# A change to a kernel

A Trainium2 kernel in Tile for eight cores. Each change is traced through the code before it is run; then its result is given, and at the end why.

## The reference

~~~python
import math
import jax, jax.numpy as jnp
from jax import lax
import numpy as np
D_MODEL = 1024
BATCH = 1
SEQ = 1024
DEPTH = 2
N_A = max(1, DEPTH // 2)
N_B = DEPTH - N_A
D_RNN = 1280
RNN_BLOCKS = 10
RNN_BW = D_RNN // RNN_BLOCKS
CONV_WIDTH = 4
LRU_C = 8.0
N_HEADS = 8
QK_NOPE = 128
QK_ROPE = 64
V_DIM = 128
KV_RANK = 256
Q_RANK = 384
ROPE_THETA = 10000.0
Q_BLOCK = 128
ATTN_SCALE = (QK_NOPE + QK_ROPE) ** -0.5
EPS = 1e-6
kernel_name = "yoco_rglru_mla_hybrid"
def rms_norm(x, g):
    xf = x.astype(jnp.float32)
    y = xf * lax.rsqrt(jnp.mean(xf * xf, axis=-1, keepdims=True) + EPS)
    return (y * g.astype(jnp.float32)).astype(x.dtype)
def rope_tables(seq_len):
    pos = jnp.arange(seq_len, dtype=jnp.float32)
    inv = ROPE_THETA ** (-jnp.arange(0, QK_ROPE, 2, dtype=jnp.float32) / QK_ROPE)
    ang = pos[:, None] * inv[None, :]
    return jnp.cos(ang), jnp.sin(ang)
def apply_rope(x, cos, sin):
    xf = x.astype(jnp.float32)
    x1, x2 = jnp.split(xf, 2, axis=-1)
    out = jnp.concatenate([x1 * cos - x2 * sin, x2 * cos + x1 * sin], axis=-1)
    return out.astype(x.dtype)
def causal_depthwise_conv(x, w, b):
    c = x.shape[-1]
    y = lax.conv_general_dilated(
        x, w[:, None, :].astype(x.dtype), window_strides=(1,),
        padding=[(CONV_WIDTH - 1, 0)], dimension_numbers=("NWC", "WIO", "NWC"),
        feature_group_count=c)
    return y + b
def _lin_combine(left, right):
    a1, b1 = left
    a2, b2 = right
    return a1 * a2, a2 * b1 + b2
def rglru_layer(x, norm_g, w_in, conv_w, conv_b, w_rg, b_rg, w_ig, b_ig, lam, w_out):
    bsz, seq, _ = x.shape
    h = rms_norm(x, norm_g)
    u = h @ w_in
    xb, gate = u[..., :D_RNN], u[..., D_RNN:]
    xb = causal_depthwise_conv(xb, conv_w, conv_b)
    xblk = xb.reshape(bsz, seq, RNN_BLOCKS, RNN_BW)
    r = jax.nn.sigmoid(jnp.einsum("bsnc,ncd->bsnd", xblk, w_rg).reshape(bsz, seq, D_RNN) + b_rg)
    i = jax.nn.sigmoid(jnp.einsum("bsnc,ncd->bsnd", xblk, w_ig).reshape(bsz, seq, D_RNN) + b_ig)
    log_a = -LRU_C * r.astype(jnp.float32) * jax.nn.softplus(-lam.astype(jnp.float32))
    a = jnp.exp(log_a)
    bterm = jnp.sqrt(-jnp.expm1(2.0 * log_a)) * (i * xb).astype(jnp.float32)
    _, hs = lax.associative_scan(_lin_combine, (a, bterm), axis=1)
    y = hs.astype(x.dtype) * jax.nn.silu(gate)
    return y @ w_out
def mla_shared_kv(x_stream, norm_kv, w_dkv, kv_norm, w_uk, w_uv, cos, sin):
    h = rms_norm(x_stream, norm_kv)
    ckr = h @ w_dkv
    c_kv = rms_norm(ckr[..., :KV_RANK], kv_norm)
    k_rope = apply_rope(ckr[..., KV_RANK:], cos[None], sin[None])
    k_nope = jnp.einsum("bsc,chd->bshd", c_kv, w_uk)
    v = jnp.einsum("bsc,chd->bshd", c_kv, w_uv)
    return k_nope, k_rope, v
def causal_block_attention(q_nope, q_rope, k_nope, k_rope, v):
    bsz, seq, nh, _ = q_nope.shape
    nb = seq // Q_BLOCK
    qn = q_nope.reshape(bsz, nb, Q_BLOCK, nh, QK_NOPE).transpose(1, 0, 2, 3, 4)
    qr = q_rope.reshape(bsz, nb, Q_BLOCK, nh, QK_ROPE).transpose(1, 0, 2, 3, 4)
    kpos = jnp.arange(seq)
    def one_block(args):
        qn_b, qr_b, bi = args
        s = jnp.einsum("bqhd,bkhd->bhqk", qn_b, k_nope, preferred_element_type=jnp.float32)
        s = s + jnp.einsum("bqhr,bkr->bhqk", qr_b, k_rope, preferred_element_type=jnp.float32)
        s = s * ATTN_SCALE
        qpos = bi * Q_BLOCK + jnp.arange(Q_BLOCK)
        mask = kpos[None, :] <= qpos[:, None]
        s = jnp.where(mask[None, None], s, -jnp.inf)
        p = jax.nn.softmax(s, axis=-1)
        return jnp.einsum("bhqk,bkhd->bqhd", p.astype(v.dtype), v)
    o = lax.map(one_block, (qn, qr, jnp.arange(nb)))
    return o.transpose(1, 0, 2, 3, 4).reshape(bsz, seq, nh, V_DIM)
def mla_layer(x, norm_g, w_in, q_norm, w_uq, w_out, k_nope, k_rope, v, cos, sin):
    bsz, seq, _ = x.shape
    h = rms_norm(x, norm_g)
    u = h @ w_in
    c_q = rms_norm(u[..., :Q_RANK], q_norm)
    gate = u[..., Q_RANK:]
    q = jnp.einsum("bsc,chd->bshd", c_q, w_uq)
    q_nope = q[..., :QK_NOPE]
    q_rope = apply_rope(q[..., QK_NOPE:], cos[None, :, None], sin[None, :, None])
    o = causal_block_attention(q_nope, q_rope, k_nope, k_rope, v)
    y = o.reshape(bsz, seq, N_HEADS * V_DIM) * jax.nn.silu(gate)
    return y @ w_out
def setup_float32(seed: int = 0) -> dict:
    key = jax.random.key(0)
    ks = jax.random.split(key, 24)
    f32 = jnp.float32
    nrm = lambda k, shape, fan_in: jax.random.normal(k, shape, f32) * (fan_in ** -0.5)
    gain = lambda k, shape: 1.0 + 0.02 * jax.random.normal(k, shape, f32)
    small = lambda k, shape: 0.01 * jax.random.normal(k, shape, f32)
    u = jax.random.uniform(ks[8], (N_A, D_RNN), f32, 0.9, 0.999)
    a0 = u ** (1.0 / LRU_C)
    lam = jnp.log(a0) - jnp.log1p(-a0)
    return {
        "x": jax.random.normal(ks[0], (BATCH, SEQ, D_MODEL), f32),
        "norm_a": gain(ks[1], (N_A, D_MODEL)),
        "w_in_a": nrm(ks[2], (N_A, D_MODEL, 2 * D_RNN), D_MODEL),
        "conv_w": nrm(ks[3], (N_A, CONV_WIDTH, D_RNN), CONV_WIDTH),
        "conv_b": small(ks[4], (N_A, D_RNN)),
        "w_rg": nrm(ks[5], (N_A, RNN_BLOCKS, RNN_BW, RNN_BW), RNN_BW),
        "b_rg": small(ks[6], (N_A, D_RNN)),
        "w_ig": nrm(ks[7], (N_A, RNN_BLOCKS, RNN_BW, RNN_BW), RNN_BW),
        "b_ig": small(ks[9], (N_A, D_RNN)),
        "lru_lambda": lam,
        "w_out_a": nrm(ks[10], (N_A, D_RNN, D_MODEL), D_RNN),
        "norm_kv": gain(ks[11], (D_MODEL,)),
        "w_dkv": nrm(ks[12], (D_MODEL, KV_RANK + QK_ROPE), D_MODEL),
        "kv_norm": gain(ks[13], (KV_RANK,)),
        "w_uk": nrm(ks[14], (KV_RANK, N_HEADS, QK_NOPE), KV_RANK),
        "w_uv": nrm(ks[15], (KV_RANK, N_HEADS, V_DIM), KV_RANK),
        "norm_b": gain(ks[16], (N_B, D_MODEL)),
        "w_in_b": nrm(ks[17], (N_B, D_MODEL, Q_RANK + N_HEADS * V_DIM), D_MODEL),
        "q_norm": gain(ks[18], (N_B, Q_RANK)),
        "w_uq": nrm(ks[19], (N_B, Q_RANK, N_HEADS, QK_NOPE + QK_ROPE), Q_RANK),
        "w_out_b": nrm(ks[20], (N_B, N_HEADS * V_DIM, D_MODEL), N_HEADS * V_DIM),
        "final_norm": gain(ks[21], (D_MODEL,)),
    }
def reference_float32(x, norm_a, w_in_a, conv_w, conv_b, w_rg, b_rg, w_ig, b_ig, lru_lambda, w_out_a,
              norm_kv, w_dkv, kv_norm, w_uk, w_uv,
              norm_b, w_in_b, q_norm, w_uq, w_out_b, final_norm):
    seq = x.shape[1]
    cos, sin = rope_tables(seq)
    k_nope = k_rope = v = None
    for layer in range(DEPTH):
        if layer < N_A:
            x = x + rglru_layer(x, norm_a[layer], w_in_a[layer], conv_w[layer], conv_b[layer],
                                w_rg[layer], b_rg[layer], w_ig[layer], b_ig[layer],
                                lru_lambda[layer], w_out_a[layer])
        else:
            if layer == N_A:
                k_nope, k_rope, v = mla_shared_kv(x, norm_kv, w_dkv, kv_norm, w_uk, w_uv, cos, sin)
            j = layer - N_A
            x = x + mla_layer(x, norm_b[j], w_in_b[j], q_norm[j], w_uq[j], w_out_b[j],
                              k_nope, k_rope, v, cos, sin)
    return rms_norm(x, final_norm)
_drawn_inputs = setup_float32
def setup_float32(seed=0):
    import zlib
    import numpy as np
    out = dict(_drawn_inputs(seed))
    spreads = {}
    factors = {'norm_a': 5.453,
     'b_rg': 8.0,
     'b_ig': 8.0,
     'norm_kv': 8.0,
     'kv_norm': 8.0,
     'norm_b': 8.0,
     'q_norm': 8.0,
     'final_norm': 2.748}
    for name, (base, spread) in spreads.items():
        noise = np.random.default_rng([zlib.crc32(name.encode()), seed]).standard_normal(out[name].shape)
        drawn = base * np.exp(spread * noise) if base else spread * noise
        out[name] = __import__('jax').numpy.asarray(drawn.astype(out[name].dtype))
    for name, factor in factors.items():
        out[name] = (out[name] * factor).astype(out[name].dtype)
    return out
def setup_inputs():
    return {k: jnp.asarray(v).astype(jnp.bfloat16) for k, v in setup_float32(0).items()}
def reference(**inputs):
    out = reference_float32(**{k: v.astype(jnp.float32) for k, v in inputs.items()})
    return jax.tree.map(lambda v: v.astype(jnp.bfloat16), out)
~~~

## The kernel

This version passes the check below. Parts that the changes do not touch are left out, as marked.

~~~python
import numpy as np
from concourse import mybir, bass
import concourse.tile as tile
from concourse import replica_groups as rg
ACT = mybir.ActivationFunctionType
OP = mybir.AluOpType
AX = mybir.AxisListType
BF = mybir.dt.bfloat16
F32 = mybir.dt.float32
F16 = mybir.dt.float16
G8 = [list(range(8))]
ALL = ("core_a", "core_b", "hbm")
S = 1024
D = 1024
R = 1280
EPS = 1e-6
SCALE = (128 + 64) ** -0.5
# ... lines 18 to 48 left out
def _peer(arm, rank):
    base = arm.logical - arm.logical % 8
    phys = rg.logical_to_physical_core_id(base + rank, 0)
    ca = rg.CoreAddress.from_physical(phys)
    return ca.pnc, ca.rid, rg.get_dma_mask_from_physical(arm.pa.phys, phys)
def _engines(mask):
    return bin(mask).count("1")
def kernel(tc, ins, outs):
# ... lines 57 to 61 left out
    V, A, P, T, SY = nc.vector, nc.scalar, nc.gpsimd, nc.tensor, nc.sync
    E = mybir.EngineType
    with tc.sbuf_pool(name="sb", bufs=1) as sb:
        la_cm = tc.sbuf_pool(name="la", bufs=1)
        la = la_cm.__enter__()
        pa_cm = tc.psum_pool(name="pa", bufs=8)
        pp = pa_cm.__enter__()
        def bank(name, shape=(128, 512), dt=F32):
            return pp.tile(list(shape), dt, name=name, tag="bank")
        pid = SY.partition_id()
        vpid = V.partition_id()
        ppid = P.partition_id()
        pown0 = (ppid % 2) * 128
        own0 = (vpid % 2) * 128
        oth0 = 128 - own0
        xo = la.tile([128, 2, D], BF, name="xo")
        for a in range(2):
            SY.dma_start(out=xo[:, a, :], in_=ins["x"][0, bass.ds((pid // 2) * 256 + 128 * a, 128), :])
        xh = la.tile([3, D], BF, name="xh")
        SY.dma_start(out=xh[:], in_=ins["x"][0, bass.ds((((pid // 2) + 3) % 4) * 256 + 253, 3), :])
        pct = sb.tile([128, 137], F32, name="pct")
        SY.dma_start(out=pct[:], in_=pc_d[bass.ds(pid, 1), :, :].rearrange("a p f -> (a p) f"))
        lamr = la.tile([5, 128], BF, name="lamr")
        A.dma_start(out=lamr[:], in_=ins["lru_lambda"][0].rearrange("(t p) -> t p", p=128))
        ident = sb.tile([128, 128], F16, name="ident")
        A.dma_start(out=ident[:], in_=id_d[:, :])
# ... lines 88 to 93 left out
        rows = {}
# ... lines 95 to 122 left out
        SY.dma_start(out=wrg[:], in_=ins["w_rg"][0].rearrange("n c d -> c n d"))
        SY.dma_start(out=wig[:], in_=ins["w_ig"][0].rearrange("n c d -> c n d"))
        load_win(640, 1280, 1280)
        woa = sb.tile([128, 5, D], BF, name="woa")
        SY.dma_start(out=woa[:], in_=ins["w_out_a"][0].rearrange("(k p) n -> p k n", p=128))
        wdkv = la.tile([128, 8, 320], BF, name="wdkv")
        SY.dma_start(out=wdkv[:], in_=ins["w_dkv"][:, :].rearrange("(k p) n -> p k n", p=128))
        wib = sb.tile([128, 8, 1408], BF, name="wib")
        SY.dma_start(out=wib[:, :, 0:384], in_=ins["w_in_b"][0, :, 0:384].rearrange("(k p) n -> p k n", p=128))
        wuk = sb.tile([128, 2, 128], BF, name="wuk")
        SY.dma_start(out=wuk[:], in_=ins["w_uk"][:, 0, :].rearrange("(k p) n -> p k n", p=128))
        wuv = sb.tile([128, 2, 128], BF, name="wuv")
        SY.dma_start(out=wuv[:], in_=ins["w_uv"][:, 0, :].rearrange("(k p) n -> p k n", p=128))
        wuq = sb.tile([128, 3, 256], BF, name="wuq")
        uq = ins["w_uq"][0, :, 0, :].rearrange("(k p) n -> p k n", p=128)
        SY.dma_start(out=wuq[:, :, 0:192], in_=uq)
        SY.dma_start(out=wuq[:, :, 192:224], in_=uq[:, :, 160:192])
        SY.dma_start(out=wuq[:, :, 224:256], in_=uq[:, :, 128:160])
        def load_wib(c0, c1):
            SY.dma_start(out=wib[:, :, c0:c1], in_=ins["w_in_b"][0, :, c0:c1].rearrange("(k p) n -> p k n", p=128))
        load_wib(384, 640)
        identb = sb.tile([128, 128], BF, name="identb")
        mhalf = sb.tile([128, 2], F32, name="mhalf")
        V.memset(mhalf[:], -0.5)
        def powm(out, ms, eps=EPS):
            n, p = out.shape[1], out.shape[0]
            if eps:
                P.tensor_scalar(ms, ms, eps, None, op0=OP.add)
            P.tensor_tensor(out, ms, mhalf[0:p, 0:n], op=OP.pow)
        ms_cm = tc.manual_schedule(engines={E.Activation, E.PE, E.DVE, E.Pool, E.SP})
# ... lines 153 to 159 stand in the diff
        def spin(n, w=512):
            pw0 = bank("pw0")
            for k in range(n):
                T.matmul(pw0[:, 0:w], lhsT=ones[:, 0:128], rhs=ones[:, 0:w], start=True, stop=True)
        spin(5)
        plam = bank("plam", (128, 8), BF)
# ... lines 166 to 185 stand in the diff
            a, b = rows[nm]
            return prm[:, a:b]
        spin(5)
        ppar = bank("ppar", (128, 64), BF)
        T.transpose(ppar[:], par[:], identb[0:64, 0:64])
        spin(2)
# ... lines 192 to 205 stand in the diff
        for t in (0, 4):
# ... lines 207 to 231 stand in the diff
        tl = la.tile([128, NT, TW], F32, name="tl")
        sv = la.tile([128, NT, TW], F16, name="sv")
        ix = la.tile([128, NT, TW], F16, name="ix")
        qx = la.tile([128, NT, TW], F16, name="qx")
        pf = la.tile([128, NT, TW], F16, name="pf")
        bt = la.tile([128, NT, TW], F16, name="bt")
        hs = la.tile([128, NT, TW], F16, name="hs")
# ... lines 239 to 263 stand in the diff
                T.matmul(pc[:, 0:TW], lhsT=diag[:, t, j, :], rhs=xb[:, t, j:j + TW], start=(j == 0), stop=(j == 3))
            V.tensor_scalar(xc[:, t, :], pc[:, 0:TW], prms("cb")[:, t:t + 1], None, op0=OP.add)
        def decay(t):
            V.scalar_tensor_tensor(qx[:, t, :], av[:, t, :], 1.0, ix[:, t, :], op0=OP.add, op1=OP.mult)
            V.tensor_tensor_scan(pf[:, t, :], av[:, t, :], zero[:], 1.0, op0=OP.mult, op1=OP.add)
        def mm_gates(t):
            pr = bank("pr")
            T.matmul(pr[:, 0:TW], lhsT=wrg[:, t, :], rhs=xc[:, t, :], start=True, stop=True)
            pi = bank("pi")
# ... lines 273 to 280 stand in the diff
        def mm_gate(t):
            pg = bank("pg")
            for k in range(8):
                T.matmul(pg[:, 0:TW], lhsT=win[:, k, 640 + 128 * t:768 + 128 * t], rhs=hT[:, k, 3:259], start=(k == 0), stop=(k == 7))
            pgs[t] = pg
        mm_xb(0)
# ... lines 287 to 303 stand in the diff
        decay(3)
        for t in range(NT):
            mm_gate(t)
        ppar2 = bank("ppar2", (128, 32), BF)
        T.transpose(ppar2[:], par2[:], identb[0:32, 0:32])
        decay(NT - 1)
        for t in range(NT):
            A.activation(sv[:, t, :], tl[:, t, :], ACT.Sqrt, scale=0.25)
        for t in range(NT):
            A.activation(sg[:, t, :], pgs[t][:, 0:TW], ACT.Silu)
# ... lines 314 to 322 stand in the diff
            inp(P, t)
        for t in range(NT):
            if t in (0, 2):
                inp(V, t)
            V.tensor_tensor_scan(hs[:, t, :], av[:, t, :], bt[:, t, :], 0.0, op0=OP.mult, op1=OP.add)
        V.tensor_copy(csrc[:, 5:10].unsqueeze(2), hs[:, :, TW - 1:TW])
        xres = sb.tile([128, D], BF, name="xres")
        with tc.collective(replica_groups=G8, shared_outs=[cg[:]], sems=1, alternate_barrier_sems=True) as cc:
            inc = cc.remote_dma_broadcast_einops(cg[:], csrc[:], remote_sem=cc.sems[0], repeat="R p f -> S p R f")
            P.tensor_copy(xres[:], xo[:, bass.ds(ppid % 2, 1), :].rearrange("p a f -> p (a f)"))
            cc.wait_inc(cc.sems[0], inc, acquire=[cg[:]])
# ... lines 334 to 343 stand in the diff
            A.activation(wdkvn[:, k, :], wdkv[:, k, :], ACT.Copy, scale=prms("nkv")[:, k:k + 1])
        pw = bank("pw")
# ... lines 346 to 360 stand in the diff
        cs = la.tile([128, NT, 5], F32, name="cs")
        V.tensor_tensor_scan(cs[:].rearrange("p t c -> p (t c)"), ca[:].rearrange("p t c -> p (t c)"),
                             ch[:].rearrange("p t c -> p (t c)"), 0.0, op0=OP.mult, op1=OP.add)
# ... lines 364 to 416 stand in the diff
        V.tensor_scalar(rtab[:], pct[:, 0:128], rs1[:], None, op0=OP.mult)
        pkv = bank("pkv")
        for k in range(8):
            T.matmul(pkv[:, 0:320], lhsT=hT2[k // 4][:, k % 4, :], rhs=wdkvn[:, k, :], start=(k == 0), stop=(k == 7))
        pq = bank("pq")
        for k in range(8):
            T.matmul(pq[:, 0:384], lhsT=hT2[k // 4][:, k % 4, :], rhs=wibn[:, k, :], start=(k == 0), stop=(k == 7))
        la_cm.__exit__(None, None, None)
        at_cm = tc.sbuf_pool(name="at", bufs=1, reuse_waits="tile")
        at = at_cm.__enter__()
        msl = at.tile([128, 2], F32, name="msl")
        rsl = at.tile([128, 2], F32, name="rsl")
        ckr = at.tile([128, 384], F16, name="ckr")
# ... lines 430 to 434 left out
        def latent(ps, n, j):
            A.activation(sq[:, 0:n], ps[:, 0:n], ACT.Square, scale=n ** -0.5, accum_out=msl[:, j:j + 1])
            V.scalar_tensor_tensor(msl[:, j:j + 1], msx[:], EPS, msl[:, j:j + 1], op0=OP.mult, op1=OP.add)
            powm(rsl[:, j:j + 1], msl[:, j:j + 1], 0.0)
        def send_t(src, dst):
            pt = bank("pt3", (128, 3, 128), F16)
# ... lines 441 to 445 left out
        def gate_mm(i0, i1):
            for i in range(i0, i1):
                hh, k = divmod(i, 8)
# ... lines 449 to 453 left out
        gq = at.tile([128, 3, 8, 128], F16, name="gq")
        with tc.collective(replica_groups=G8, shared_outs=[gkv[:], gq[:]], sems=2, alternate_barrier_sems=True) as cc:
            latent(pkv, 256, 0)
            for k in range(4):
                A.activation(hb[:, k, :], hT2[0][:, k, :], ACT.Copy, scale=prms("nb")[:, k:k + 1])
            V.tensor_tensor(kt1[:], pkv[:, 256:320], rtab[:, 0:64], op=OP.mult)
            V.tensor_tensor(kt2[:, 0:32], pkv[:, 288:320], rtab[:, 64:96], op=OP.mult)
            V.tensor_tensor(kt2[:, 32:64], pkv[:, 256:288], rtab[:, 96:128], op=OP.mult)
            V.tensor_tensor(ckr[:, 256:320], kt1[:], kt2[:], op=OP.add)
            V.tensor_tensor(ckr[:, 320:384], kt1[:], kt2[:], op=OP.add)
            gate_mm(0, 1)
            V.tensor_scalar(ckr[:, 0:256], pkv[:, 0:256], rsl[:, 0:1], None, op0=OP.mult)
            latent(pq, 384, 1)
            for k in range(4, 8):
                A.activation(hb[:, k, :], hT2[1][:, k - 4, :], ACT.Copy, scale=prms("nb")[:, k:k + 1])
            send_t(ckr, skv)
            gate_mm(1, 6)
            V.tensor_scalar(cq[:], pq[:, 0:384], rsl[:, 1:2], None, op0=OP.mult)
            send_t(cq, scq)
            i1 = cc.remote_dma_broadcast_einops(gkv[:], skv[:], remote_sem=cc.sems[0], repeat="R p t f -> S p t R f")
# ... lines 474 to 482 stand in the diff
        wob = at.tile([128, 8, D], BF, name="wob")
        SY.dma_start(out=wob[:], in_=ins["w_out_b"][0].rearrange("(k p) n -> p k n", p=128))
        fn = at.tile([128, D], BF, name="fn")
        SY.dma_start(out=fn[:], in_=ins["final_norm"][:].unsqueeze(0).to_broadcast([128, D]))
        wukn = at.tile([128, 2, 128], F16, name="wukn")
        wuvn = at.tile([128, 2, 128], F16, name="wuvn")
        wuqn = at.tile([128, 3, 256], F16, name="wuqn")
        for k in range(2):
            V.tensor_scalar(wukn[:, k, :], wuk[:, k, :], prms("kvn")[:, k:k + 1], None, op0=OP.mult)
            V.tensor_scalar(wuvn[:, k, :], wuv[:, k, :], prms("kvn")[:, k:k + 1], None, op0=OP.mult)
        for k in range(3):
            V.tensor_scalar(wuqn[:, k, :], wuq[:, k, :], prms("qn")[:, k:k + 1], None, op0=OP.mult)
        vv = at.tile([128, 8, 128], F16, name="vv")
        mq = at.tile([128, 128], BF, name="mq")
        P.memset(mq[:], 0.0)
        P.affine_select(out=mq[:], in_=mq[:], pattern=[[-1, 128]], compare_op=OP.is_ge, fill=-1e30, base=0, channel_multiplier=1)
        kT = at.tile([128, S], F16, name="kT")
        kr = gkv[:, 2, :, :].rearrange("p r f -> p (r f)")
        qTa = at.tile([128, S], F16, name="qTa")
        qra = at.tile([128, S], F16, name="qra")
        qr = [qra[:, 128 * i:128 * i + 128] for i in range(8)]
        gate_act(0)
        expw = at.tile([128, 1], F32, name="expw")
        psk = [bank("pk") for _ in range(2)]
        for hh in range(2):
            for k in range(2):
                T.matmul(psk[hh][:], lhsT=wukn[:, k, :], rhs=gkv[:, k, 4 * hh:4 * hh + 4, :].rearrange("p r f -> p (r f)"), start=(k == 0), stop=(k == 1))
        A.activation(kT[:, 0:512], psk[0][:], ACT.Copy)
        V.tensor_copy(kT[:, 512:1024], psk[1][:])
        gate_mm(13, 16)
        gate_act(1)
        A.activation(expw[:], mhalf[:, 0:1], ACT.Exp)
        pa_cm.__exit__(None, None, None)
        pb_cm = tc.psum_pool(name="pb", bufs=2, reuse_waits="tile")
        pb = pb_cm.__enter__()
        def vals(hh):
            ps = pb.tile([128, 4, 128], F32, name="pv", tag="flip")
            for b4 in range(4):
# ... lines 521 to 540 stand in the diff
        den = at.tile([128, 8], F32, name="den")
        rd = at.tile([128, 8], F32, name="rd")
        def q_of(i):
            return qTa[:, 128 * i:128 * i + 128]
        def score_mm(*blocks):
            pst = pb.tile([128, 1024], F32, name="s1")
            for n, i in enumerate(blocks):
                nk = (i + 1) * 128
                ps = pst[:, 512 * n:]
                npc = 1 if nk <= 512 else 2
                for pcx in range(npc):
                    k0 = 512 * pcx
                    w = min(512, nk - k0)
                    last = pcx == npc - 1
                    T.matmul(ps[:, k0:k0 + w], lhsT=q_of(i), rhs=kT[:, k0:k0 + w], start=True, stop=False)
                    T.matmul(ps[:, k0:k0 + w], lhsT=qr[i], rhs=kr[:, k0:k0 + w], start=False, stop=not last)
# ... lines 557 to 578 stand in the diff
            for i in blocks:
                for j in range(i + 1):
# ... lines 581 to 632 stand in the diff
                T.matmul(pfs[h][:, 0:256], lhsT=identb[:], rhs=src[:, 256 * h:256 * h + 256], start=st, stop=False)
        pw2 = pb.tile([128, 512], F32, name="pw2", tag="misc")
        for k in range(4):
            T.matmul(pw2[:], lhsT=wob[:, k, 0:128], rhs=wob[:, k, 0:512], start=True, stop=True)
        with tc.collective(replica_groups=G8, shared_outs=[go[:]], sems=1, alternate_barrier_sems=True) as cc:
            inc = cc.remote_dma_broadcast_einops(go[:], so[:], remote_sem=cc.sems[0], rearrange="R p S f -> S p R f")
            cc.wait_inc(cc.sems[0], inc, acquire=[go[:]])
        y2 = at.tile([128, D], F16, name="y2")
        yT = at.tile([128, 8, 128], F16, name="yT")
        for g in range(2):
            V.tensor_tensor(y2[:, 512 * g:512 * g + 512], go[:, 4 * g:4 * g + 4, :].rearrange("p r f -> p (r f)"), sgb[:, 512 * g:512 * g + 512], op=OP.mult)
            pt = pb.tile([128, 4, 128], F16, name="pt4", tag="misc")
            for k4 in range(4):
                T.transpose(pt[:, k4, :], y2[:, 512 * g + 128 * k4:512 * g + 128 * k4 + 128], ident[:])
            if g == 0:
                A.activation(yT[:, 4 * g:4 * g + 4, :], pt[:], ACT.Copy)
            else:
                V.tensor_copy(yT[:, 4 * g:4 * g + 4, :], pt[:])
        with tc.collective(replica_groups=G8, shared_outs=[g_[:] for g_ in gob], sems=4, alternate_barrier_sems=True) as cc:
            xf = at.tile([128, D], F32, name="xf")
            ms3 = at.tile([128, 4], F32, name="ms3")
            for h in range(4):
                c = slice(256 * h, 256 * h + 256)
                ps = pfs[h][:, 0:256]
# ... lines 657 to 668 left out
            for arm in tc.SwitchCoreId([E.Pool], n=128):
                me = arm.logical % 8
                if me:
                    pnc, rid, mask = _peer(arm, 0)
                    for h in range(4):
                        cc.remote_dma(gob[h][:, me, :], ob[h][:], remote_sem=cc.sems[h], pid=pnc, routing_id=rid, dma_engine_mask=mask)
                else:
                    cc.wait_entry_barrier(synchronizes=[g_[:] for g_ in gob])
# ... lines 677 to 679 left out
                    for h in range(4):
                        cc.wait_inc(cc.sems[h], tot, acquire=[gob[h][:]])
# ... lines 682 to 689 left out
~~~

## The check

Each version is built for the chip and then run in the instruction-level simulator with its race detector on. The run must end, and the outputs must be finite and agree with the reference within bounds. A version can fail by a data race, a semaphore race, a deadlock, NaN or inf, wrong values, a read of memory that it has not written, or a refusal by the build. The simulator fills memory that was never written with NaN and refuses most reads of bytes that still belong to an earlier tile. Tile gives a tile its slot at its first write; tiles of one tag take their slots in the order in which the code first writes them, while other ready work may be reordered; a deadlock over slots is found when the kernel is built.

## Change 1, to the kernel above

~~~diff
--- before.py
+++ after.py
@@ -153,7 +153,8 @@
         ms_cm.__enter__()
         sq = sb.tile([128, D], F32, name="sq")
         sqv = la.tile([128, D], BF, name="sqv")
-        msa = la.tile([128, 2], F32, name="msa")
+        msa = la.tile([128, 1], F32, name="msa")
+        msb = la.tile([128, 1], F32, name="msb")
         msh = la.tile([3, 1], F32, name="msh")
         sqh = la.tile([3, D], F32, name="sqh")
         V.tensor_copy(identb[:], ident[:])
@@ -166,20 +167,18 @@
         T.transpose(plam[:, 0:5], lamr[:], identb[0:5, 0:5])
         lam = la.tile([128, 5], F32, name="lam")
         V.tensor_copy(lam[:], plam[:, 0:5])
-        sp0 = la.tile([128, 5], F32, name="sp0")
-        sp1 = la.tile([128, 5], F32, name="sp1")
         nsp = la.tile([128, 5], F32, name="nsp")
-        nsp2 = la.tile([128, 5], F32, name="nsp2")
-        A.activation(sp0[:], lam[:], ACT.Abs)
-        A.activation(sp0[:], sp0[:], ACT.Exp, scale=-1.0)
-        V.tensor_scalar(sp1[:], lam[:], -1.0, 0.0, op0=OP.mult, op1=OP.max)
-        V.scalar_tensor_tensor(sqv[:], xo[:, 0, :], 1.0 / 1024.0, xo[:, 0, :], op0=OP.mult, op1=OP.mult, accum_out=msa[:, 0:1])
-        A.activation(sq[:], xo[:, 1, :], ACT.Square, scale=1.0 / 32.0, accum_out=msa[:, 1:2])
+        A.activation(nsp[:], lam[:], ACT.Softplus, scale=-1.0)
+        A.activation(sq[:], xo[:, 0, :], ACT.Square, scale=1.0 / 32.0, accum_out=msa[:])
         A.activation(sqh[:], xh[:], ACT.Square, scale=1.0 / 32.0, accum_out=msh[:])
-        A.activation(sp0[:], sp0[:], ACT.Ln, bias=1.0)
+        warm = la.tile([128, 1], F32, name="warm")
+        A.activation(warm[:], mhalf[:, 0:1], ACT.Tanh)
+        V.scalar_tensor_tensor(sqv[:], xo[:, 1, :], 1.0 / 1024.0, xo[:, 1, :], op0=OP.mult, op1=OP.mult, accum_out=msb[:])
         rstd = la.tile([128, 2], F32, name="rstd")
         rstdh = la.tile([3, 1], F32, name="rstdh")
-        powm(rstd[:], msa[:])
+        powm(rstd[:, 0:1], msa[:])
+        V.tensor_scalar(msb[:], msb[:], EPS, None, op0=OP.add)
+        powm(rstd[:, 1:2], msb[:], 0.0)
         powm(rstdh[:], msh[:])
         prm = sb.tile([128, 96], F32, name="prm")
         def prms(nm):
@@ -192,14 +191,11 @@
         rx = sb.tile([128, 1], F32, name="rx")
         rx32 = sb.tile([128, 1], F32, name="rx32")
         rx2e = sb.tile([128, 1], F32, name="rx2e")
+        xn = la.tile([128, 2, D], F16, name="xn")
+        V.tensor_scalar(xn[:, 0, :], xo[:, 0, :], rstd[:, 0:1], None, op0=OP.mult)
         V.tensor_copy(prm[:, 0:64], ppar[:])
-        hb2 = la.tile([128, 10], F32, name="hb2")
-        V.tensor_scalar(hb2[:], prm[:, rows["brg"][0]:rows["big"][1]], 0.5, None, op0=OP.mult)
-        xn = la.tile([128, 2, D], F16, name="xn")
-        for a in range(2):
-            V.tensor_scalar(xn[:, a, :], xo[:, a, :], rstd[:, a:a + 1], None, op0=OP.mult)
+        V.tensor_scalar(xn[:, 1, :], xo[:, 1, :], rstd[:, 1:2], None, op0=OP.mult)
         xhn = la.tile([3, D], F16, name="xhn")
-        V.tensor_scalar(xhn[:], xh[:], rstdh[:], pct[0:3, 136:137], op0=OP.mult, op1=OP.mult)
         cw = prms("cw")
         NT, TW = 5, 256
         diag = la.tile([128, 5, 4, 128], BF, name="diag")
@@ -207,25 +203,30 @@
             for j in range(4):
                 P.tensor_scalar(diag[:, t, j, :], identb[:], cw[:, j * 5 + t:j * 5 + t + 1], None, op0=OP.mult)
         hT = la.tile([128, 8, 259], F16, name="hT")
-        pts = [bank("pt", (128, 4, 256), F16) for _ in range(2)]
+        pts = [[bank("pt", (128, 4, 128), F16) for _ in range(2)] for _ in range(2)]
         for a in range(2):
             for k in range(8):
-                T.transpose(pts[k // 4][:, k % 4, 128 * a:128 * a + 128], xn[:, a, 128 * k:128 * k + 128], ident[:])
+                T.transpose(pts[a][k // 4][:, k % 4, :], xn[:, a, 128 * k:128 * k + 128], ident[:])
+        na = prms("na").unsqueeze(2)
+        def hT_evac(a):
+            c = slice(3 + 128 * a, 131 + 128 * a)
+            V.tensor_tensor(hT[:, 0:4, c], pts[a][0][:], na[:, 0:4].to_broadcast([128, 4, 128]), op=OP.mult)
+            for k in range(4, 8):
+                A.activation(hT[:, k, c], pts[a][1][:, k - 4, :], ACT.Copy, scale=prms("na")[:, k:k + 1])
+        hT_evac(0)
+        V.tensor_scalar(xhn[:], xh[:], rstdh[:], pct[0:3, 136:137], op0=OP.mult, op1=OP.mult)
         pth = bank("pth", (128, 8, 4), F16)
         spin(2, 256)
         for k in range(8):
             T.transpose(pth[:, k, 0:3], xhn[:, 128 * k:128 * k + 128], ident[0:3, 0:3])
         spin(4, 256)
-        na = prms("na").unsqueeze(2)
-        for h in range(2):
-            V.tensor_tensor(hT[:, 2 * h:2 * h + 2, 3:259], pts[0][:, 2 * h:2 * h + 2, :], na[:, 2 * h:2 * h + 2].to_broadcast([128, 2, 256]), op=OP.mult)
-        for k in range(4, 8):
-            A.activation(hT[:, k, 3:259], pts[1][:, k - 4, :], ACT.Copy, scale=prms("na")[:, k:k + 1])
-        warm = la.tile([128, 1], F32, name="warm")
-        A.activation(warm[:], mhalf[:, 0:1], ACT.Tanh)
+        hT_evac(1)
         V.tensor_tensor(hT[:, :, 0:3], pth[:, :, 0:3], na.to_broadcast([128, 8, 3]), op=OP.mult)
+        hb2 = la.tile([128, 10], F32, name="hb2")
+        V.tensor_scalar(hb2[:], prm[:, rows["brg"][0]:rows["big"][1]], 0.5, None, op0=OP.mult)
         xb = la.tile([128, NT, 259], F16, name="xb")
         xc = la.tile([128, NT, TW], F16, name="xc")
+        L = la.tile([128, NT, TW], F32, name="L")
         thr = la.tile([128, NT, TW], F32, name="thr")
         thi = la.tile([128, NT, TW], F16, name="thi")
         av = la.tile([128, NT, TW], F32, name="av")
@@ -239,25 +240,30 @@
         sg = la.tile([128, NT, TW], F16, name="sg")
         ya = sb.tile([128, NT, 128], F16, name="ya")
         yb = sb.tile([128, NT, 128], F16, name="yb")
-        u = sb.tile([128, NT, TW], F16, name="u")
-        w = la.tile([128, NT, TW], F16, name="w")
+        yt = la.tile([128, NT, 128], F16, name="yt")
         zero = la.tile([128, TW], F16, name="zero")
         V.memset(zero[:], 0.0)
-        V.tensor_tensor(nsp[:], sp0[:], sp1[:], op=OP.add)
+        V.tensor_scalar(nsp[:], nsp[:], 2.0, None, op0=OP.mult)
         for t in (1, 2, 3):
             for j in range(4):
                 V.tensor_scalar(diag[:, t, j, :], identb[:], cw[:, j * 5 + t:j * 5 + t + 1], None, op0=OP.mult)
-        V.tensor_scalar(nsp2[:], nsp[:], -4.0, None, op0=OP.mult)
-        V.tensor_scalar(nsp[:], nsp[:], 2.0, None, op0=OP.mult)
+        V.tensor_copy(rx[:], rstd[:, bass.ds(vpid % 2, 1)])
+        V.scalar_tensor_tensor(rx2e[:], rx[:], EPS, rx[:], op0=OP.mult, op1=OP.mult)
+        V.tensor_scalar(rx32[:], rx[:], 1.0 / 32.0, None, op0=OP.mult)
         ca = la.tile([128, NT, 5], F32, name="ca")
         ch = la.tile([128, NT, 5], F32, name="ch")
         csrc = la.tile([128, 10], F32, name="csrc")
         cg = la.tile([128, 8, 10], F32, name="cg")
+        pxb = {}
+        def xb_copy(t):
+            A.activation(xb[:, t, :], pxb[t][:, 0:259], ACT.Copy)
         def mm_xb(t):
             ps = bank("xbps")
             for k in range(8):
                 T.matmul(ps[:, 0:259], lhsT=win[:, k, 128 * t:128 * t + 128], rhs=hT[:, k, :], start=(k == 0), stop=(k == 7))
-            A.activation(xb[:, t, :], ps[:, 0:259], ACT.Copy)
+            pxb[t] = ps
+            if t < 3:
+                xb_copy(t)
         def mm_conv(t):
             pc = bank("pc")
             for j in range(4):
@@ -273,8 +279,14 @@
             T.matmul(pi[:, 0:TW], lhsT=wig[:, t, :], rhs=xc[:, t, :], start=True, stop=True)
             A.activation(thr[:, t, :], pr[:, 0:TW], ACT.Tanh, scale=0.5, bias=hb2[:, t:t + 1])
             A.activation(thi[:, t, :], pi[:, 0:TW], ACT.Tanh, scale=0.5, bias=hb2[:, NT + t:NT + t + 1])
-            A.activation(av[:, t, :], thr[:, t, :], ACT.Exp, scale=nsp2[:, t:t + 1], bias=nsp2[:, t:t + 1])
-            A.activation(tl[:, t, :], thr[:, t, :], ACT.Tanh, scale=nsp[:, t:t + 1], bias=nsp[:, t:t + 1])
+            V.tensor_scalar(L[:, t, :], thr[:, t, :], 1.0, nsp[:, t:t + 1], op0=OP.add, op1=OP.mult)
+            if t + 3 < NT:
+                xb_copy(t + 3)
+            A.activation(av[:, t, :], L[:, t, :], ACT.Exp, scale=-2.0)
+            A.activation(tl[:, t, :], L[:, t, :], ACT.Tanh)
+            if t == NT - 1:
+                V.scalar_tensor_tensor(ix[:, t, :], thi[:, t, :], 1.0, xc[:, t, :], op0=OP.add, op1=OP.mult)
+                return
             P.tensor_tensor(ix[:, t, :], thi[:, t, :], xc[:, t, :], op=OP.mult)
             P.tensor_tensor(ix[:, t, :], ix[:, t, :], xc[:, t, :], op=OP.add)
         pgs = {}
@@ -287,17 +299,17 @@
         mm_xb(1)
         mm_conv(0)
         mm_xb(2)
-        mm_gates(0)
         mm_conv(1)
         mm_xb(3)
+        mm_gates(0)
+        mm_conv(2)
+        mm_xb(4)
         mm_gates(1)
-        mm_conv(2)
         decay(0)
-        mm_xb(4)
+        mm_conv(3)
         mm_gates(2)
-        mm_conv(3)
+        decay(1)
         mm_conv(4)
-        decay(1)
         mm_gates(3)
         decay(2)
         mm_gates(4)
@@ -314,9 +326,7 @@
         V.memset(ca[:], 0.0)
         V.memset(ch[:], 0.0)
         V.tensor_copy(csrc[:, 0:5].unsqueeze(2), pf[:, :, TW - 1:TW])
-        V.tensor_copy(rx[:], rstd[:, bass.ds(vpid % 2, 1)])
-        V.scalar_tensor_tensor(rx2e[:], rx[:], EPS, rx[:], op0=OP.mult, op1=OP.mult)
-        V.tensor_scalar(rx32[:], rx[:], 1.0 / 32.0, None, op0=OP.mult)
+        V.tensor_copy(prm[:, 64:96], ppar2[:])
         def inp(eng, t):
             eng.tensor_tensor(bt[:, t, :], sv[:, t, :], qx[:, t, :], op=OP.mult)
         for t in (1, 3, 4):
@@ -334,10 +344,11 @@
         fence = sb.tile([1, 10], F32, name="fence")
         SY.dma_start(out=fence[:], in_=cg[0:1, 0, :])
         load_wib(640, 1024)
+        u = la.tile([128, NT, 128], F16, name="u")
+        w = la.tile([128, NT, 128], F16, name="w")
         for t in range(NT):
-            V.tensor_tensor(u[:, t, :], hs[:, t, :], sg[:, t, :], op=OP.mult)
-        V.tensor_tensor(w[:], pf[:], sg[:], op=OP.mult)
-        V.tensor_copy(prm[:, 64:96], ppar2[:])
+            V.tensor_tensor(u[:, t, :], hs[:, t, bass.ds(oth0, 128)], sg[:, t, bass.ds(oth0, 128)], op=OP.mult)
+        V.tensor_tensor(w[:], pf[:, :, bass.ds(oth0, 128)], sg[:, :, bass.ds(oth0, 128)], op=OP.mult)
         wdkvn = sb.tile([128, 8, 320], F16, name="wdkvn")
         wibn = sb.tile([128, 8, 384], F16, name="wibn")
         for k in range(8):
@@ -346,15 +357,14 @@
         for t in range(NT):
             for k in range(2):
                 T.matmul(pw[:], lhsT=hs[:, t, 128 * k:128 * k + 128], rhs=woa[:, t, 512 * k:512 * k + 512], start=True, stop=True)
-        poa = [bank("poa") for _ in range(2)]
-        pob = [bank("pob") for _ in range(2)]
-        uoth = sb.tile([128, NT, 128], F16, name="uoth")
-        V.tensor_copy(uoth[:], u[:, :, bass.ds(oth0, 128)])
+        CS = ((0, 512), (512, 768), (768, 1024))
+        poa = [bank("poa", (128, c1 - c0)) for c0, c1 in CS]
+        pob = [bank("pob", (128, c1 - c0)) for c0, c1 in CS]
         for k in range(NT):
-            for hh in range(2):
-                T.matmul(poa[hh][:], lhsT=uoth[:, k, :], rhs=woa[:, k, 512 * hh:512 * hh + 512], start=(k == 0), stop=False)
-        for hh in range(2):
-            T.matmul(pob[hh][:], lhsT=identb[:], rhs=xres[:, 512 * hh:512 * hh + 512], start=True, stop=False)
+            for j, (c0, c1) in enumerate(CS):
+                T.matmul(poa[j][:], lhsT=u[:, k, :], rhs=woa[:, k, c0:c1], start=(k == 0), stop=False)
+        for j, (c0, c1) in enumerate(CS):
+            T.matmul(pob[j][:], lhsT=identb[:], rhs=xres[:, c0:c1], start=True, stop=False)
         cgv = cg[:].rearrange("p (c g) x -> p g x c", g=2)[:, bass.ds(vpid % 2, 1)]
         V.tensor_copy(ca[:, :, 1:5], cgv[:, :, 0:5, :].rearrange("p g t c -> p (g t) c"))
         V.tensor_copy(ch[:, :, 1:5], cgv[:, :, 5:10, :].rearrange("p g t c -> p (g t) c"))
@@ -364,53 +374,56 @@
         carry = la.tile([128, NT], F32, name="carry")
         V.tensor_copy(carry[:].unsqueeze(2), cs[:, :, bass.ds(vpid // 2, 1)])
         for t in range(NT):
-            V.tensor_scalar(ya[:, t, :], w[:, t, bass.ds(oth0, 128)], carry[:, t:t + 1], None, op0=OP.mult)
+            V.tensor_scalar(ya[:, t, :], w[:, t, :], carry[:, t:t + 1], None, op0=OP.mult)
         for t in range(NT):
-            V.scalar_tensor_tensor(yb[:, t, :], w[:, t, bass.ds(own0, 128)], carry[:, t:t + 1], u[:, t, bass.ds(own0, 128)], op0=OP.mult, op1=OP.add)
+            V.scalar_tensor_tensor(yt[:, t, :], pf[:, t, bass.ds(own0, 128)], carry[:, t:t + 1], hs[:, t, bass.ds(own0, 128)], op0=OP.mult, op1=OP.add)
+            V.tensor_tensor(yb[:, t, :], yt[:, t, :], sg[:, t, bass.ds(own0, 128)], op=OP.mult)
+        snd = [sb.tile([128, c1 - c0], F16, name=f"snd{c0}") for c0, c1 in CS]
+        rcv = [sb.tile([128, c1 - c0], F16, name=f"rcv{c0}") for c0, c1 in CS]
+        for j, (c0, c1) in enumerate(CS):
+            for k in range(NT):
+                T.matmul(poa[j][:], lhsT=ya[:, k, :], rhs=woa[:, k, c0:c1], start=False, stop=(k == NT - 1))
+            A.activation(snd[j][:], poa[j][:], ACT.Copy)
+        with tc.collective(replica_groups=G8, shared_outs=[r_[:] for r_ in rcv], sems=3, alternate_barrier_sems=True) as cc:
+            for arm in tc.SwitchCoreId([E.Pool], n=128):
+                pnc, rid, mask = _peer(arm, (arm.logical % 8) ^ 1)
+                for j in range(3):
+                    cc.remote_dma(rcv[j][:], snd[j][:], remote_sem=cc.sems[j], pid=pnc, routing_id=rid, dma_engine_mask=mask)
+                for j in range(3):
+                    cc.wait_inc(cc.sems[j], _engines(mask), acquire=[rcv[j][:]])
         for k in range(8):
             V.tensor_scalar(wibn[:, k, :], wib[:, k, 0:384], prms("nb")[:, k:k + 1], None, op0=OP.mult)
-        snd = [sb.tile([128, 512], F16, name=f"snd{h}") for h in range(2)]
-        rcv = [sb.tile([128, 512], F16, name=f"rcv{h}") for h in range(2)]
-        for hh in range(2):
-            for k in range(NT):
-                T.matmul(poa[hh][:], lhsT=ya[:, k, :], rhs=woa[:, k, 512 * hh:512 * hh + 512], start=False, stop=(k == NT - 1))
-            A.activation(snd[hh][:], poa[hh][:], ACT.Copy)
-        with tc.collective(replica_groups=G8, shared_outs=[rcv[0][:], rcv[1][:]], sems=2, alternate_barrier_sems=True) as cc:
-            for arm in tc.SwitchCoreId([E.Pool], n=128):
-                pnc, rid, mask = _peer(arm, (arm.logical % 8) ^ 1)
-                for hh in range(2):
-                    cc.remote_dma(rcv[hh][:], snd[hh][:], remote_sem=cc.sems[hh], pid=pnc, routing_id=rid, dma_engine_mask=mask)
-                for hh in range(2):
-                    cc.wait_inc(cc.sems[hh], _engines(mask), acquire=[rcv[hh][:]])
         fenceb = sb.tile([1, 16], F16, name="fenceb")
-        SY.dma_start(out=fenceb[:], in_=rcv[1][0:1, 0:16])
+        SY.dma_start(out=fenceb[:], in_=rcv[2][0:1, 0:16])
         load_wib(1024, 1408)
         qt = sb.tile([128, S], F16, name="qt")
         SY.dma_start(out=qt[:], in_=qt_d[:, :])
         x1h = sb.tile([128, D], BF, name="x1h")
         x1l = sb.tile([128, D], BF, name="x1l")
         n16 = sb.tile([128, D], F16, name="n16")
-        ms2 = sb.tile([128, 2], F32, name="ms2")
+        ms2 = sb.tile([128, 3], F32, name="ms2")
         hT2 = [sb.tile([128, 4, 128], F16, name=f"hT2_{h}") for h in range(2)]
         hb = sb.tile([128, 8, 128], F16, name="hb")
-        for k in range(NT):
-            for hh in range(2):
-                T.matmul(pob[hh][:], lhsT=yb[:, k, :], rhs=woa[:, k, 512 * hh:512 * hh + 512], start=False, stop=False)
+        for j, (c0, c1) in enumerate(CS):
+            for k in range(NT):
+                T.matmul(pob[j][:], lhsT=yb[:, k, :], rhs=woa[:, k, c0:c1], start=False, stop=False)
+        for j in range(3):
+            T.matmul(pob[j][:], lhsT=ident[:], rhs=rcv[j][:], start=False, stop=True)
+        V.tensor_scalar(n16[:, 0:512], pob[0][:], rx[:], None, op0=OP.mult)
+        V.tensor_scalar(n16[:, 512:768], pob[1][:], rx[:], None, op0=OP.mult)
+        A.activation(n16[:, 768:1024], pob[2][:], ACT.Copy, scale=rx[:])
         for hh in range(2):
-            T.matmul(pob[hh][:], lhsT=ident[:], rhs=rcv[hh][:], start=False, stop=True)
-        V.tensor_scalar(n16[:, 0:512], pob[0][:], rx[:], None, op0=OP.mult)
-        A.activation(n16[:, 512:1024], pob[1][:], ACT.Copy, scale=rx[:])
-        for hh in range(2):
-            c = slice(512 * hh, 512 * hh + 512)
             pt = bank("pt2", (128, 4, 128), F16)
             for k4 in range(4):
                 T.transpose(pt[:, k4, :], n16[:, 512 * hh + 128 * k4:512 * hh + 128 * k4 + 128], ident[:])
             V.tensor_copy(hT2[hh][:], pt[:])
-            A.activation(sq[:, c], pob[hh][:], ACT.Square, scale=rx32[:], accum_out=ms2[:, hh:hh + 1])
-        for hh in range(2):
-            A.activation(x1h[:, 512 * hh:512 * hh + 512], pob[hh][:], ACT.Copy)
+        for j, (c0, c1) in enumerate(CS):
+            A.activation(sq[:, c0:c1], pob[j][:], ACT.Square, scale=rx32[:], accum_out=ms2[:, j:j + 1])
+        for j, (c0, c1) in enumerate(CS):
+            A.activation(x1h[:, c0:c1], pob[j][:], ACT.Copy)
         msx = sb.tile([128, 1], F32, name="msx")
         V.scalar_tensor_tensor(msx[:], ms2[:, 0:1], rx2e[:], ms2[:, 1:2], op0=OP.add, op1=OP.add)
+        V.tensor_tensor(msx[:], msx[:], ms2[:, 2:3], op=OP.add)
         rs1 = sb.tile([128, 1], F32, name="rs1")
         powm(rs1[:], msx[:], 0.0)
         rtab = sb.tile([128, 128], F32, name="rtab")
@@ -474,9 +487,8 @@
             i2 = cc.remote_dma_broadcast_einops(gq[:], scq[:], remote_sem=cc.sems[1], repeat="R p t f -> S p t R f")
             cc.wait_inc(cc.sems[0], i1, acquire=[gkv[:]])
             cc.wait_inc(cc.sems[1], i2, acquire=[gq[:]])
-        for hh in range(2):
-            c = slice(512 * hh, 512 * hh + 512)
-            V.tensor_tensor(x1l[:, c], pob[hh][:], x1h[:, c], op=OP.subtract)
+        for j, (c0, c1) in enumerate(CS):
+            V.tensor_tensor(x1l[:, c0:c1], pob[j][:], x1h[:, c0:c1], op=OP.subtract)
         gate_mm(6, 13)
         fence2 = at.tile([1, 16], F16, name="fence2")
         SY.dma_start(out=fence2[:], in_=gq[0:1, 0, 0, 0:16])
@@ -521,20 +533,19 @@
                 for k in range(2):
                     T.matmul(ps[:, b4, :], lhsT=gkv[:, k, 4 * hh + b4, :], rhs=wuvn[:, k, :], start=(k == 0), stop=(k == 1))
             return ps
-        def queries(p, direct):
-            c = slice(256 * p, 256 * p + 256)
+        def q_mm(b0, nb):
             ps = [pb.tile([128, 512], F32, name="pqq", tag="misc") for _ in range(2)]
             for j in (1, 0):
                 for k in range(3):
-                    T.matmul(ps[j][:, 0:256], lhsT=wuqn[:, k, 128 * j:128 * j + 128],
-                             rhs=gq[:, k, 2 * p:2 * p + 2, :].rearrange("p r f -> p (r f)"), start=(k == 0), stop=(k == 2))
-            if direct:
-                V.tensor_tensor(qra[:, c], ps[1][:, 0:256], qt[:, c], op=OP.mult)
-            else:
-                qc = at.tile([128, 256], F16, name="qc", bufs=2)
-                A.activation(qc[:], ps[1][:, 0:256], ACT.Copy)
-                P.tensor_tensor(qra[:, c], qc[:], qt[:, c], op=OP.mult)
-            A.activation(qTa[:, c], ps[0][:, 0:256], ACT.Copy)
+                    T.matmul(ps[j][:, 0:128 * nb], lhsT=wuqn[:, k, 128 * j:128 * j + 128],
+                             rhs=gq[:, k, b0:b0 + nb, :].rearrange("p r f -> p (r f)"), start=(k == 0), stop=(k == 2))
+            return ps, slice(128 * b0, 128 * (b0 + nb)), 128 * nb
+        def q_rope_v(ps, c, n):
+            V.tensor_tensor(qra[:, c], ps[1][:, 0:n], qt[:, c], op=OP.mult)
+        def q_rope_p(ps, c, n):
+            qc = at.tile([128, 512], F16, name="qc")
+            A.activation(qc[:, 0:n], ps[1][:, 0:n], ACT.Copy)
+            P.tensor_tensor(qra[:, c], qc[:, 0:n], qt[:, c], op=OP.mult)
         so = at.tile([128, 8, 128], F16, name="so")
         go = at.tile([128, 8, 128], F16, name="go")
         pxs, pTs = {}, {}
@@ -557,22 +568,20 @@
                     if last:
                         T.matmul(ps[:, nk - 128:nk], lhsT=identb[:], rhs=mq[:], start=False, stop=True)
             return pst
-        def softmax(pst, *blocks):
-            nms = []
+        nms = {}
+        def row_max(pst, *blocks):
             for n, i in enumerate(blocks):
                 mx = at.tile([128, 1], F32, name="mx", bufs=4)
                 V.reduce_max(mx[:], pst[:, 512 * n:512 * n + (i + 1) * 128], axis=AX.X)
-                nm = at.tile([128, 1], F32, name="nm", bufs=4)
-                V.tensor_scalar(nm[:], mx[:], -SCALE, None, op0=OP.mult)
-                nms.append(nm)
+                nms[i] = at.tile([128, 1], F32, name="nm", bufs=4)
+                V.tensor_scalar(nms[i][:], mx[:], -SCALE, None, op0=OP.mult)
+        def expo(pst, *blocks):
             for n, i in enumerate(blocks):
                 nk = (i + 1) * 128
                 px = at.tile([128, 1024], F16, name="px", bufs=4)
-                A.activation(px[:, 0:nk], pst[:, 512 * n:512 * n + nk], ACT.Exp, scale=SCALE, bias=nms[n][:], accum_out=den[:, i:i + 1])
+                A.activation(px[:, 0:nk], pst[:, 512 * n:512 * n + nk], ACT.Exp, scale=SCALE, bias=nms[i][:], accum_out=den[:, i:i + 1])
                 pxs[i] = px
-        def scores(*blocks):
-            softmax(score_mm(*blocks), *blocks)
-        def flip(*blocks):
+        def flip_mm(*blocks):
             pt = pb.tile([128, 8, 128], F16, name="pt5", tag="flip")
             pT = at.tile([128, 8, 128], F16, name="pT", bufs=4)
             at0 = 0
@@ -581,52 +590,92 @@
                     T.transpose(pt[:, at0 + j, :], pxs[i][:, 128 * j:128 * j + 128], ident[:])
                 pTs[i] = pT[:, at0:at0 + i + 1, :]
                 at0 += i + 1
+            return pt, pT, at0, blocks
+        def flip_v(pt, pT, at0, blocks):
+            V.tensor_copy(pT[:, 0:min(4, at0), :], pt[:, 0:min(4, at0), :])
             for i in blocks:
                 V.reciprocal(rd[:, i:i + 1], den[:, i:i + 1])
-            V.tensor_copy(pT[:, 0:min(4, at0), :], pt[:, 0:min(4, at0), :])
-            if at0 > 4:
-                A.activation(pT[:, 4:at0, :], pt[:, 4:at0, :], ACT.Copy)
+        def flip_a(pt, pT, at0, blocks):
+            A.activation(pT[:, 4:at0, :], pt[:, 4:at0, :], ACT.Copy)
+        pov = {}
         def values(i):
             po = pb.tile([128, 128], F32, name="pov", tag="misc")
             for j in range(i + 1):
                 T.matmul(po[:], lhsT=pTs[i][:, j, :], rhs=vv[:, j, :], start=(j == 0), stop=(j == i))
-            if i % 2:
-                A.activation(so[:, i, :], po[:], ACT.Copy, scale=rd[:, i:i + 1])
+            pov[i] = po
+        def so_out(i, eng):
+            if eng is A:
+                A.activation(so[:, i, :], pov[i][:], ACT.Copy, scale=rd[:, i:i + 1])
             else:
-                V.tensor_scalar(so[:, i, :], po[:], rd[:, i:i + 1], None, op0=OP.mult)
+                V.tensor_scalar(so[:, i, :], pov[i][:], rd[:, i:i + 1], None, op0=OP.mult)
         ob = [at.tile([128, 256], BF, name=f"ob{h}") for h in range(4)]
         gob = [at.tile([128, 8, 256], BF, name=f"gob{h}") for h in range(4)]
         for h in range(4):
             P.memset(gob[h][:], 0.0)
-        queries(3, True)
+        q3 = q_mm(6, 2)
+        q_rope_v(*q3)
+        V.tensor_copy(qTa[:, q3[1]], q3[0][0][:, 0:256])
         pv = vals(0)
         A.activation(vv[:, 0:4, :], pv[:], ACT.Copy)
         s7 = score_mm(7)
-        queries(2, False)
-        softmax(s7, 7)
-        scores(6)
+        q2 = q_mm(4, 2)
+        q_rope_p(*q2)
+        A.activation(qTa[:, q2[1]], q2[0][0][:, 0:256], ACT.Copy)
+        s6 = score_mm(6)
+        row_max(s7, 7)
+        expo(s7, 7)
+        row_max(s6, 6)
+        q1 = q_mm(0, 4)
+        V.tensor_copy(qTa[:, q1[1]], q1[0][0][:])
+        expo(s6, 6)
+        q_rope_p(*q1)
+        s5 = score_mm(5)
+        f7 = flip_mm(7)
+        row_max(s5, 5)
+        flip_v(*f7)
+        flip_a(*f7)
+        expo(s5, 5)
+        s4 = score_mm(4)
         pv = vals(1)
+        f6 = flip_mm(6)
+        row_max(s4, 4)
         V.tensor_copy(vv[:, 4:8, :], pv[:])
-        flip(7)
-        scores(5)
-        queries(1, False)
-        flip(6)
-        scores(4)
+        expo(s4, 4)
+        flip_v(*f6)
+        flip_a(*f6)
+        s32 = score_mm(3, 2)
         values(7)
-        queries(0, False)
-        flip(5)
-        scores(3, 2)
+        f5 = flip_mm(5)
+        row_max(s32, 3, 2)
+        so_out(7, A)
+        flip_a(*f5)
+        flip_v(*f5)
+        expo(s32, 3, 2)
+        s10 = score_mm(1, 0)
         values(6)
-        flip(4)
-        scores(1, 0)
+        f4 = flip_mm(4)
+        so_out(6, V)
+        row_max(s10, 1, 0)
+        flip_v(*f4)
+        flip_a(*f4)
         values(5)
-        flip(3, 2)
+        so_out(5, V)
+        expo(s10, 1, 0)
+        f32_ = flip_mm(3, 2)
         values(4)
-        flip(1, 0)
+        flip_v(*f32_)
+        flip_a(*f32_)
+        so_out(4, V)
+        f10 = flip_mm(1, 0)
+        flip_v(*f10)
         values(3)
+        so_out(3, A)
         values(2)
+        so_out(2, V)
         values(1)
+        so_out(1, A)
         values(0)
+        so_out(0, V)
         pfs = [pb.tile([128, 512], F32, name=f"pfin{h}", tag=("s1", "s1", "flip", "flip")[h]) for h in range(4)]
         for h in range(4):
             for src, st in ((x1h, True), (x1l, False)):
~~~

### Trace

1. Hunks in order.
   - `msa` splits into `msa` and `msb`. `nsp` comes from one `ACT.Softplus`; `sp0`, `sp1` and `nsp2` go.
   - `xn[:, 0]` moves ahead of the `prm` copy, and `hb2` moves later. Four `pts` tiles of tag bank replace two, emptied by `hT_evac(a)`.
   - `L` is new. `xb_copy(3)` and `xb_copy(4)` move into `mm_gates`, and the t = 4 `ix` goes to Vector. Conv and gate order shifts.
   - The `rx` group and the `prm[:, 64:96]` copy move earlier. `u` and `w` shrink to 128 columns in `la`; `uoth` goes; `yt` is new.
   - `CS` makes three column pieces: `poa`, `pob`, `snd`, `rcv`, three semaphores, `ms2` of width 3.
   - Attention splits into `q_mm`, `row_max`, `expo`, `flip_mm`, `flip_v`, `flip_a`, `so_out`, in a new order over tags s1, misc and flip.

2. Norms. ScalarE writes `msa` and Pool adds EPS in `powm`. Vector writes `msb`, adds EPS itself, then `powm(rstd[:, 1:2], msb[:], 0.0)` skips the add. EPS enters once for each half. `mhalf[0:p, 0:1]` matches the widths, and `mhalf` is memset before `warm` reads it. Both `rstd` columns precede `rx`, and `rx` is in `sb`, so `la` closing does not strand it.

3. Decay arithmetic. Softplus at scale -1 gives sp = softplus(-lam), and Vector doubles it. `L` = (thr + 1)·2sp, so `Exp` at scale -2 gives exp(-4sp(1 + thr)), which equals the old scale and bias `nsp2` = -4sp. `Tanh(L)` equals the old tanh(2sp·thr + 2sp). For t = 4, (thi + 1)·xc equals Pool's product plus `xc`, and `decay(4)` reads it later on Vector. Is Softplus accepted by the builder and modelled? The Trainium skill's ScalarE page lists functions with an ellipsis and does not name it, so this stays a residual risk rather than a finding.

4. Are `xb` pieces written before the convolution reads them? Copies 0, 1 and 2 occur in `mm_xb`. `mm_gates(0)` issues `xb_copy(3)`, and `mm_xb(3)` precedes it. `mm_gates(1)` issues `xb_copy(4)` after `mm_xb(4)`. `mm_conv(3)` follows gates(1), and `mm_conv(4)` follows gates(2). For t = 2, t + 3 = 5 fails the test. ScalarE waits for `L` only after its own `thr`, so Vector and ScalarE form no cycle.

5. Front banks. Before `pts` come pw0, plam, pw0, ppar, pw0. With four `pts` the ninth tile follows the first by eight, which only PE used. The next are pw0, pth, pw0, xb0, xb1, pc0. `xb1` is eight after `pts[0][0]`, emptied by `hT_evac(0)`. `xb2` is eight after `pts[1][0]`, emptied by `hT_evac(1)`; that comes after `xhn` on Vector and needs no later PE output. `pr2` is eight after `xb3`, copied in gates(0); `pi3` is eight after `xb4`, copied in gates(1). No wait points backward. `hT` columns 3–130, 131–258 and 0–2 are all written before `mm_xb(0)`.

6. Middle banks. `poa` and `pob` take six, with `pw` seven. The five `pgs` are freed by Silu on ScalarE, which waits for no later matmul, and `ppar2` by the earlier Vector copy. During the latent collective the live set is three `pob` (held until `x1l`), `pkv`, `pq`, one gate bank and two `pt3`: eight at most, even if `pkv` is counted past its last read. Is a strict rotation a danger? Under it, the passing code's second `pt3` would already stand eight after its first `pob`. Slots drawn from released tiles avoid that. The bodies of `send_t` and `gate_mm` are left out, so how `pt3` is emptied is not shown; on the printed count it fits.

7. Output projection. `u` and `w` take the other half; `yt` = pf·carry + hs, and times `sg` it equals the former w·carry + u. All are first written after `sg` and `hs`, and PE has read `u` before `la` closes. Pieces of 512, 256 and 256 fp32 each fit one bank, with one start per bank. `msx` adds `ms2` columns 0 and 1 plus `rx2e`, then column 2. All three are written by the Square loop.

8. Pair exchange. Three `remote_dma` calls use `sems[0]`, `sems[1]` and `sems[2]`, each awaited with `_engines(mask)` and acquiring its own `rcv[j]`. `snd[j]` is written by ScalarE after the last `poa[j]` matmul, and `sems=3` matches. One transfer per semaphore means no foreign increment can meet a wait. `fenceb` reads `rcv[2][0:1, 0:16]`, within 256 columns. `pob[j]` consumes matching widths.

9. Bank sharing. ScalarE squares `pob[0]` while Vector may read it for `n16`. The Trainium skill's PSUM page says two readers of one bank and quadrant collide; the two reads belong to one tile, whose tracker serialises different engines on a bank. The same covers `flip_v` and `flip_a`. That closes it.

10. Attention slots: s1 is 2 × 2 banks, misc 2, flip 2, total 8.
    - s1 order is s7, s6, s5, s4, s32, s10. s5 needs `expo(s7)`; s4 needs `expo(s6)`; s32 needs `expo(s5)`; s10 needs `expo(s4)`. Each precedes on ScalarE any operation needing the waiting tile.
    - misc: q3 is freed by two Vector operations, q2 by `qc` and `qTa` on ScalarE ahead of `expo(s7)`, q1 likewise. Then values 7 and 6; values(5) needs `so_out(7, A)`, values(4) needs `so_out(6, V)`, values(3) needs `so_out(5, V)`, values(0) needs `so_out(2, V)`. All are earlier in their queues.
    - flip: pv0, f7, pv1, f6, f5, f4, f32, f10. f6 needs flip 7 drained; f5 needs the `vv[:, 4:8]` copy; f10 needs flip 4 drained. No cycle.

11. Rotating SBUF tiles. The fifth `nm` (block 3) needs `expo(s7)`; the fifth `px` needs `flip_mm(7)`; the fifth `pT` (f32) needs values(7), earlier on PE. `px` of block 0 needs `flip_mm(4)`, issued before `expo(s10)` can block it. Single `qc` waits for Pool's q2 multiply. `reciprocal` follows `den` in every case: block 1 and 0 `expo` precedes `flip_mm(1, 0)`. f10 has three pieces, all under `min(4, at0)`; f32 has seven, four on Vector and three on ScalarE.

12. Query coverage. q3 covers blocks 6–7, q2 4–5, q1 0–3; each is written before s7/s6, s5/s4 and s32/s10. `rhs` is at most 512 columns.

13. Forecast: SBUF growth is about 6 KiB in `la` against about 4 KiB less in `sb`. The riskiest access is s5 taking s7's banks, closed by `expo(s7, 7)` earlier on ScalarE. The unseen acceptance of Softplus and the hidden `send_t` remain the doubts; the printed lines point to a pass.

Verdict before the run: it passes the check (chance of passing: 83 in 100).

### Result

The version passed the check.

## Why change 1 passed

A near version produced NaN or inf:

~~~text
concourse.bass_interp.WorkerFailure: Worker process crashed during simulation: 1 (exit code 1), 2 (exit code 1), 3 (exit code 1), 4 (exit code 1), 5 (exit code 1), 6 (exit code 1), 7 (exit code 1), 8 (exit code 1)
Worker 1 raised bass_rust.NonfiniteError: pth_245 has 3072 nan elements, 100%
(The other workers' errors are in this exception's `raised`, and on stderr.)
~~~

From that version to this one:

~~~diff
--- before.py
+++ after.py
@@ -208,4 +208,12 @@
             for k in range(8):
                 T.transpose(pts[a][k // 4][:, k % 4, :], xn[:, a, 128 * k:128 * k + 128], ident[:])
+        na = prms("na").unsqueeze(2)
+        def hT_evac(a):
+            c = slice(3 + 128 * a, 131 + 128 * a)
+            V.tensor_tensor(hT[:, 0:4, c], pts[a][0][:], na[:, 0:4].to_broadcast([128, 4, 128]), op=OP.mult)
+            for k in range(4, 8):
+                A.activation(hT[:, k, c], pts[a][1][:, k - 4, :], ACT.Copy, scale=prms("na")[:, k:k + 1])
+        hT_evac(0)
+        V.tensor_scalar(xhn[:], xh[:], rstdh[:], pct[0:3, 136:137], op0=OP.mult, op1=OP.mult)
         pth = bank("pth", (128, 8, 4), F16)
         spin(2, 256)
@@ -213,12 +221,5 @@
             T.transpose(pth[:, k, 0:3], xhn[:, 128 * k:128 * k + 128], ident[0:3, 0:3])
         spin(4, 256)
-        na = prms("na").unsqueeze(2)
-        for a in range(2):
-            c = slice(3 + 128 * a, 131 + 128 * a)
-            V.tensor_tensor(hT[:, 0:4, c], pts[a][0][:], na[:, 0:4].to_broadcast([128, 4, 128]), op=OP.mult)
-            if a == 0:
-                V.tensor_scalar(xhn[:], xh[:], rstdh[:], pct[0:3, 136:137], op0=OP.mult, op1=OP.mult)
-            for k in range(4, 8):
-                A.activation(hT[:, k, c], pts[a][1][:, k - 4, :], ACT.Copy, scale=prms("na")[:, k:k + 1])
+        hT_evac(1)
         V.tensor_tensor(hT[:, :, 0:3], pth[:, :, 0:3], na.to_broadcast([128, 8, 3]), op=OP.mult)
         hb2 = la.tile([128, 10], F32, name="hb2")
~~~

The place easiest to break is the tile of three halo rows, `xhn`. The change moves its write, `V.tensor_scalar(xhn[:], xh[:], rstdh[:], pct[0:3, 136:137], ...)`, down past the `pts` transposes, while `T.transpose(pth[:, k, 0:3], xhn[:, 128 * k:128 * k + 128], ...)` reads it. In the passing version the write stands after `hT_evac(0)` and before `pth = bank("pth", ...)`, so the code names the writer before the eight reads and Tile makes the transposes wait for it.

In the near version that write sat inside the `for a in range(2)` loop, after the eight transposes. Tile tracks dependencies in the order the code is written. A read with no earlier writer has nothing to wait for; the later write is then only a write-after-read. PE therefore transposed bytes nobody had written, which the check's simulator fills with NaN.

The message fits: `pth_245 has 3072 nan elements, 100%`, and 128 partitions × 8 slices × 3 columns = 3072, every element of the transposes' outputs `pth[:, k, 0:3]`. It names `pth`, the destination; that `xhn` is the source follows from the moved line.

In the kernel before the change, `xhn` was written ahead of the `pts` and `pth` transposes. The deciding rule comes from the code's order and Tile's tracking.

The trace in hindsight. The forecast was right. Step 5 came nearest the deciding place: it lists `pth` in the bank order and has `hT` columns "0–2" written before `mm_xb(0)`, but it never asks whether `xhn` is written before the `pth` transposes, the one thing the near version got wrong. Step 10 is false in one clause: `q1 likewise` does not hold, since q1's `qTa` copy is a `V.tensor_copy` and its `qc` copy on ScalarE stands after `expo(s6, 6)`, not ahead of `expo(s7, 7)`. Both copies still stand before `values(7)`, so that step's conclusion is unharmed. The Softplus doubt of step 3 is settled for the build and the simulator only; a run on the chip is not run. The pass also shows the bank rotation and the tag order of steps 5, 6, 10 and 11 build without a cycle. Step 6 rested on the left-out bodies of `send_t` and `gate_mm`, and on a guess about how slots are drawn.

To carry over. When a tile's write is moved later in the code to shift engine work, check that it still stands above every line that reads what it writes, on other engines too: Tile orders a read only behind writes traced before it.
